# A change to a kernel

A Trainium2 kernel in Tile. Each change is traced through the code before it is run; then its result is given, and at the end why.

## The inputs

From the reference program:

~~~python
D_MODEL = 1024
BATCH = 1
SEQ = 1024
DEPTH = 1
N_MIXERS = 4
QBLOCK = 128
NORM_EPS = 1e-6
NEG_BIG = -1e30
F32 = jnp.float32
DA_HEADS = 8
DA_HEAD_DIM = 64
DA_IN_WIDTH = 3 * DA_HEADS * 2 * DA_HEAD_DIM
NSA_HEADS = 16
NSA_KV_GROUPS = 2
NSA_HEAD_DIM = 64
NSA_QBLOCK = 64
CMP_BLOCK = 32
CMP_STRIDE = 16
CMP_HIDDEN = 256
SEL_BLOCK = 64
N_SELECT = 8
WINDOW = 512
NSA_IN_WIDTH = NSA_HEADS * NSA_HEAD_DIM + 6 * NSA_KV_GROUPS * NSA_HEAD_DIM + 3 * NSA_HEADS
GDN_HEADS = 8
GDN_HEAD_DIM = 128
GDN_CHUNK = 64
GDN_IN_WIDTH = 4 * GDN_HEADS * GDN_HEAD_DIM + 2 * GDN_HEADS
CONV_WIDTH = 4
LRU_WIDTH = D_MODEL
LRU_BLOCKS = 4
LRU_C = 8.0
N_GROUPS = 4
EXPERTS_PER_GROUP = 4
N_EXPERTS = N_GROUPS * EXPERTS_PER_GROUP
TOP_K_IN_GROUP = 2
D_EXPERT = 512
kernel_name = 'hybrid_interleaved_diffattn_nsa_gdn_rglru_hmoe'
~~~

The reference program's inputs, by name, type and shape:

~~~text
x: float32 [1, 1024, 1024]
norm_mix: float32 [1, 1024]
norm_ffn: float32 [1, 1024]
da_w_in: float32 [1, 1024, 3072]
da_q_norm: float32 [1, 64]
da_k_norm: float32 [1, 64]
da_lambda_q1: float32 [1, 64]
da_lambda_k1: float32 [1, 64]
da_lambda_q2: float32 [1, 64]
da_lambda_k2: float32 [1, 64]
da_subln: float32 [1, 128]
da_w_out: float32 [1, 1024, 1024]
nsa_w_in: float32 [0, 1024, 1840]
nsa_q_norm: float32 [0, 64]
nsa_k_norm: float32 [0, 3, 64]
nsa_cmp_pos: float32 [0, 2, 32, 64]
nsa_cmp_w1: float32 [0, 2, 2048, 256]
nsa_cmp_w2: float32 [0, 2, 256, 64]
nsa_w_out: float32 [0, 1024, 1024]
gdn_w_in: float32 [0, 1024, 4112]
gdn_conv_w: float32 [0, 4, 3072]
gdn_a_log: float32 [0, 8]
gdn_dt_bias: float32 [0, 8]
gdn_out_norm: float32 [0, 128]
gdn_w_out: float32 [0, 1024, 1024]
lru_w_in: float32 [0, 1024, 2048]
lru_conv_w: float32 [0, 4, 1024]
lru_conv_b: float32 [0, 1024]
lru_w_a: float32 [0, 4, 256, 256]
lru_b_a: float32 [0, 1024]
lru_w_x: float32 [0, 4, 256, 256]
lru_b_x: float32 [0, 1024]
lru_lambda: float32 [0, 1024]
lru_w_out: float32 [0, 1024, 1024]
moe_w_group: float32 [1, 1024, 4]
moe_b_group: float32 [1, 4]
moe_w_router: float32 [1, 1024, 16]
moe_b_router: float32 [1, 16]
moe_w_gate: float32 [1, 16, 1024, 512]
moe_w_up: float32 [1, 16, 1024, 512]
moe_w_down: float32 [1, 16, 512, 1024]
~~~

## The kernel

This version passes the check below. Parts that the changes do not touch are left out, as marked.

~~~python
from contextlib import ExitStack
import concourse.bass as bass
import concourse.tile as tile
from concourse import mybir
from concourse._compat import with_exitstack
F32 = mybir.dt.float32
F32R = mybir.dt.float32r
BF = mybir.dt.bfloat16
I32 = mybir.dt.int32
AF = mybir.ActivationFunctionType
OP = mybir.AluOpType
AX = mybir.AxisListType
PSUM = bass.MemoryType.PSUM
DRAM = bass.MemoryType.DRAM
T = 1024
D = 1024
H = 8
NT = T // 128
NK = D // 128
LAMBDA_INIT = 0.2
EPS = 1e-6
NE = 16
FE = 512
CAP = 140
REM = CAP - 128
XW = D + NE
RSQRT_MAGIC = 0x5F3759DF
@with_exitstack
def trunk_layer_kernel(ctx, tc, a, out):
    nc = tc.nc
    vec, act, pool, pe, sp = nc.vector, nc.scalar, nc.gpsimd, nc.tensor, nc.sync
    ctx.enter_context(tc.manual_schedule())
    cst = ctx.enter_context(tc.tile_pool(name="cst", bufs=1))
    dram = ctx.enter_context(tc.tile_pool(name="dram", bufs=1, space=DRAM))
    def f(ap):
        return ap.bitcast(F32)
    uid = [0]
    def rsqrt(src, n, pl, tag, eng=None, bufs=2):
        eng = eng or pool
        t = pl.tile([128, 2, n], F32, name="rs_" + tag, bufs=bufs)
        y, u = t[:, 0], t[:, 1]
        eng.tensor_scalar(y.bitcast(I32), src.bitcast(I32), -0.5, float(RSQRT_MAGIC), op0=OP.mult, op1=OP.add)
        for _ in range(3):
            eng.tensor_mul(u, y, y)
            if eng is pool:
                eng.tensor_mul(u, u, src)
                eng.tensor_scalar(u, u, -0.5, 1.5, op0=OP.mult, op1=OP.add)
                eng.tensor_mul(y, y, u)
            else:
# ... lines 50 to 55 stand in the diff
                       base=0, channel_multiplier=-1)
    o_dram = dram.tile([H - 2, 128, T], F32, name="o_dram")
    xn_dram = dram.tile([T, XW], F32, name="xn_dram")
    xin = a["x"].rearrange("b (t p) d -> (b t) p d", p=128)
    w_in = a["da_w_in"].rearrange("o (c p) (s h e) -> p (o c) s h e", p=128, s=3, h=H)
    big = ctx.enter_context(tc.tile_pool(name="big", bufs=1))
    wp = ctx.enter_context(tc.tile_pool(name="wp", bufs=11))
    def big_tile(shape, dt, name, apart=False):
        return big.tile(shape, dt, name=name, tag="b8x" if apart else "b8", bufs=2 if apart else 6)
    def w_tile(shape, dt, name):
        return wp.tile(shape, dt, name=name, tag="w")
    rt = ctx.enter_context(tc.tile_pool(name="rt", bufs=1))
    wr = rt.tile([128, NK, 20], F32, name="wr")
    b20 = rt.tile([128, 20], F32, name="b20")
    gcol = rt.tile([128, NK], F32, name="gcol")
    ramp = rt.tile([128, 4], F32, name="ramp")
# ... lines 72 to 77 stand in the diff
    thr = rt.tile([128, 8], F32, name="thr")
    rank1 = rt.tile([128, NT, NE], F32, name="rank1")
    cnt1 = rt.tile([128, NE], F32, name="cnt1")
    ia = rt.tile([128, NE, 4], F32, name="ia")
    ir = rt.tile([128, 4, 4], F32, name="ir")
    gidx = rt.tile([128, NE + 4], I32, name="gidx")
    sidx = rt.tile([128, NE + 4], I32, name="sidx")
    nround = rt.tile([128, 1], I32, name="nround")
    def routing_constants():
        with nc.allow_non_contiguous_dma(reason="small vectors"):
            sp.dma_start(gcol, a["norm_ffn"].rearrange("o (c p) -> p (o c)", p=128))
            sp.dma_start(wr[:, :, 0:4], a["moe_w_group"].rearrange("o (c p) g -> p (o c) g", p=128))
            sp.dma_start(wr[:, :, 4:20], a["moe_w_router"].rearrange("o (c p) g -> p (o c) g", p=128))
            for n, lo, k in (("moe_b_group", 0, 4), ("moe_b_router", 4, 16)):
                sp.dma_start(b20[:, lo:lo + k], bass.AP(tensor=a[n].tensor, offset=a[n].offset,
                                                          ap=[[0, 128], [1, k]]))
        pool.tensor_mul(wr, wr, gcol[:, :, None].to_broadcast([128, NK, 20]))
# ... lines 95 to 100 stand in the diff
        pool.memset(ones, 1.0)
        pool.affine_select(before, ones, pattern=[[1, 128]], compare_op=OP.is_gt, fill=0.0,
                           base=0, channel_multiplier=-1)
        pool.memset(rmask, 1.0)
        pool.affine_select(rmask, rmask, pattern=[[-REM, 4]], compare_op=OP.is_ge, fill=0.0,
                           base=0, channel_multiplier=1)
        pool.affine_select(rmask, rmask, pattern=[[REM, 4]], compare_op=OP.is_ge, fill=0.0,
                           base=REM - 1, channel_multiplier=-1)
        pool.iota(tokp[:, :, 0], pattern=[[1, NT]], base=0, channel_multiplier=0, **imp)
        pool.iota(tokp[:, :, 1], pattern=[[0, NT]], base=0, channel_multiplier=1, **imp)
        pool.memset(tokp[:, :, 2:4], 1.0)
        pool.memset(cnt1, 1.0)
    order = [4 * j + b for b in range(4) for j in range(4)]
    FIRST, REST = order[:2], (range(1, 4), range(5, NE))
    def index_masks(t):
        pm = w_tile([128, NE * CAP], BF, "pm")
        def main(e):
            vec.tensor_scalar(pm[:, e * 128:e * 128 + 128], slot1[:, :128], rank1[:, t, e:e + 1], None,
                              op0=OP.is_equal)
        def rem():
            vec.tensor_tensor(pm[:, NE * 128:].rearrange("p (b j s) -> p b j s", b=4, j=4),
                              slot1[:, None, None, 128:].to_broadcast([128, 4, 4, REM]),
                              rank1[:, t].rearrange("p (j b) -> p b j", b=4)[:, :, :, None].to_broadcast([128, 4, 4, REM]),
                              op=OP.is_equal)
        return pm, [lambda e=e: main(e) for e in FIRST] + [rem] + [lambda e=e: main(e) for r in REST for e in r]
    def index_add(t, pm, ps_pool, tag, first, part=None, bufs=1):
        ps = ps_pool.tile([128, NE + 4, 4], F32, name="ix", tag=tag, bufs=bufs)
        parts = {None: [range(NE)], 0: [range(e, e + 1) for e in FIRST], 1: REST}[part]
# ... lines 129 to 131 left out
        if part != 1:
            for b in range(4):
                m = NE * 128 + b * 4 * REM
                pe.matmul(ps[:4 * REM, NE + b], lhsT=pm[:, m:m + 4 * REM], rhs=tokp[:, t], start=True, stop=True)
        if first:
            vec.tensor_copy(ia, ps[:, :NE])
            vec.tensor_copy(ir[:4 * REM], ps[:4 * REM, NE:])
            return
        for r in parts:
            es = slice(r[0], r[-1] + 1)
            vec.tensor_add(ia[:, es], ps[:, es], ia[:, es])
        if part != 1:
            vec.tensor_add(ir[:4 * REM], ps[:4 * REM, NE:], ir[:4 * REM])
    def gather_index(lo, hi):
        src, p = (ia[:, lo:hi], 128) if hi <= NE else (ir, 4 * REM)
        u = rt.tile([128, NE], F32, name="ixu", bufs=2)[:p, :hi - lo]
        vec.scalar_tensor_tensor(u, src[:p, :, 0], 128.0, src[:p, :, 1], op0=OP.mult, op1=OP.add)
        vec.tensor_copy(gidx[:p, lo:hi], u)
    def scatter_index():
        for p, lo, n, src in ((128, 0, NE, ia), (4 * REM, NE, 4, ir)):
            u = rt.tile([128, 2, NE], F32, name="ixs", bufs=2)
            tok, d = u[:p, 0, :n], u[:p, 1, :n]
            vec.scalar_tensor_tensor(tok, src[:p, :, 0], 128.0, src[:p, :, 1], op0=OP.mult, op1=OP.add)
            vec.tensor_scalar(d, src[:p, :, 2], dump[:p, 1:2], dump[:p, 0:1], op0=OP.mult, op1=OP.add)
# ... lines 156 to 158 left out
    psS = es_ps.enter_context(tc.tile_pool(name="psS", bufs=2, space=PSUM))
    psQ = es_ps.enter_context(tc.tile_pool(name="psQ", bufs=1, space=PSUM))
    att = es_att.enter_context(tc.tile_pool(name="att", bufs=1))
    bias = att.tile([128, T], F32, name="bias")
    pool.iota(bias, pattern=[[1, T]], base=-(T - 128), channel_multiplier=-1,
              allow_small_or_imprecise_dtypes=True)
    pool.affine_select(bias, bias, pattern=[[-1, T]], compare_op=OP.is_ge, fill=-1e30,
                       base=T - 128, channel_multiplier=1)
# ... lines 167 to 177 left out
    def split_w(h, c):
# ... lines 179 to 184 left out
        act.activation(wh, r, AF.Copy, scale=g)
        vec.scalar_tensor_tensor(wl, r, g, f(wh), op0=OP.mult, op1=OP.subtract)
    xt, RX = {}, {}
    def load_x(t):
        xt[t] = w_tile([128, D], F32, "xraw")
        sp.dma_start(xt[t], xin[t])
    def norm_x(tiles, eng):
        n = len(tiles)
        ss = att.tile([128, 2], F32, name="ssx", bufs=2)[:, :n]
        for i, t in enumerate(tiles):
            sq = att.tile([128, D], F32, name="sqx", tag="pdT", bufs=2)
            act.activation(sq, xt[t], AF.Square, accum_out=ss[:, i:i + 1])
        eng.tensor_scalar(ss, ss, 1.0 / D, EPS, op0=OP.mult, op1=OP.add)
        r = rsqrt(ss, n, att, f"x{n}", eng, 8)
        for i, t in enumerate(tiles):
            RX[t] = r[:, i:i + 1]
    def transpose_x(t):
        x = xt[t]
        hT[t] = big_tile([128, 2, NK, 128], F32R, "hT", t < 2)
        both = []
        if t % 2 and t < 4:
            p8 = psS.tile([128, NK, 128], F32, name="tp8", tag="sc")
        for g in range(2):
            ps = p8[:, 4 * g:4 * g + 4] if t % 2 and t < 4 else psQ.tile([128, 4, 128], F32, name="tp", bufs=2)
# ... lines 209 to 212 left out
        for ps, hh, hl in both:
            act.activation(hh, ps, AF.Copy)
        for ps, hh, hl in both:
            vec.tensor_sub(hl, ps, f(hh))
    gm8 = att.tile([NK, 128], F32, name="gm8")
    sp.dma_start(gm8, a["norm_mix"].rearrange("o (c p) -> (o c) p", p=128))
    gm = att.tile([128, NK], F32, name="gm")
# ... lines 220 to 224 left out
    for al in ALS:
        for c in range(2):
            other = slice(64 * (1 - c), 64 * (2 - c))
            vec.tensor_scalar(al[other, c], ident[other, None, :].to_broadcast([64, 2, 128]), 0.0, None, op0=OP.mult)
    QK, SS = {}, {}
    LEAD = 4
    def qkv(h, t, part):
        if part == 0:
            if h == 0 and t < LEAD and t % 2:
                qkv.ps = psQ.tile([128, 384], F32, name="qkv", tag="po", bufs=1)
            elif (8 * h + t >= LEAD and (t - LEAD) % NT in (0, 2)):
                qkv.ps = psS.tile([128, 384], F32, name="qkv", tag="sc")
            else:
                qkv.ps = psQ.tile([128, 384], F32, name="qkv", tag="qkv", bufs=1)
        ps = qkv.ps
# ... lines 240 to 243 left out
        if part == 1:
            rs = RX[t]
# ... lines 246 to 249 left out
            act.activation(qk.rearrange("p a b -> p (a b)"), ps[:, :256], AF.Copy, scale=rs)
            v = att.tile([128, 2, 128], F32R, name="vHL", bufs=13)
            vb = att.tile([128, 128], BF, name="vb", bufs=13)
            VV[h, t] = v, vb
            act.activation(v[:, 0], ps[:, 256:], AF.Copy, scale=rs)
            vec.scalar_tensor_tensor(v[:, 1], ps[:, 256:], rs, f(v[:, 0]), op0=OP.mult, op1=OP.subtract)
            sq = att.tile([128, 4, 64], F32, name="sqk")
            act.activation(sq.rearrange("p a b -> p (a b)"), qk.rearrange("p a b -> p (a b)"), AF.Square)
            vec.tensor_reduce(SS[h, t // 2][:, t % 2], sq, axis=AX.X, op=OP.add)
            act.activation(vb, f(v[:, 0]), AF.Copy)
    QN = {}
    def qk_norm(h, p):
        ss = SS.pop((h, p)).rearrange("p a b -> p (a b)")
        pool.tensor_scalar(ss, ss, 1.0 / 64, EPS, op0=OP.mult, op1=OP.add)
        rs = rsqrt(ss, 8, att, "qk").rearrange("p (a b) -> p a b", a=2)
# ... lines 265 to 267 left out
        for j in range(2):
            pool.tensor_mul(qn[:, j], qk[:, j], rs[:, j][:, :, None].to_broadcast([128, 4, 64]))
    def qk_transpose(h, p):
# ... lines 271 to 276 left out
        q, k = (psQ.tile([128, 2, 128], F32, name="tp", bufs=2) for _ in range(2))
# ... lines 278 to 283 left out
        half = slice(0, 64), slice(64, 128)
        def kmt(part, c):
            return km[part, c, 2 * p * 128:(2 * p + 2) * 128].rearrange("p (j n) -> p j n", j=2)
        for c, (a, b) in enumerate((half, half[::-1])):
            act.activation(kmt(a, c), k[a], AF.Copy)
        for c, (a, b) in enumerate((half, half[::-1])):
            act.activation(ahp[a, c], q[a], AF.Copy, scale=gq[a, 0:1])
        for c, (a, b) in enumerate((half, half[::-1])):
            vec.tensor_sub(kmt(b, c), k[a], f(kmt(a, c)))
        for c, (a, b) in enumerate((half, half[::-1])):
            vec.scalar_tensor_tensor(alp[a, c], q[a], gq[a, 0:1], f(ahp[a, c]), op0=OP.mult, op1=OP.subtract)
            act.activation(ahp[b, c], f(ahp[a, c]), AF.Copy)
    S, SC, PDT, OU, SM = {}, {}, {}, {}, {}
    def scores(h, t):
# ... lines 298 to 302 left out
        if h not in SM:
            SM[h] = att.tile([128, NT, 4], F32, name="sm", bufs=2)
        sm = SM[h][:, t]
        nm = att.tile([128, 2], F32, name="nm", bufs=2)
        tiles = []
        for c in range(2):
            if n == 2 or c == 0:
                p2 = psS.tile([128, 2, 512], F32, name="sc")
            ps = p2 if n == 2 else p2[:, c:c + 1]
            tiles.append(ps)
            for k in range(n):
                ks = slice(k * wc, (k + 1) * wc)
# ... lines 315 to 317 left out
    def biased(h, t, c):
        st, sm, nm, tiles, n, wc, w = SC[h, t]
        sv = st[c][:, :w].rearrange("p (n w) -> p n w", n=n)
        bv = bias[:, T - w:].rearrange("p (n w) -> p n w", n=n)
        vec.tensor_tensor_reduce(sv, tiles[c][:, :n, :wc], bv, -1.0, 3e38, OP.add, OP.min, nm[:, c:c + 1])
    def expo(h, t, c):
        st, sm, nm, tiles, n, wc, w = SC[h, t]
        act.activation(st[c][:, :w], st[c][:, :w], AF.Exp, scale=-1.0, bias=nm[:, c:c + 1],
                       accum_out=sm[:, c:c + 1])
    def combine(h, t):
        st, sm, nm, tiles, n, wc, w = SC.pop((h, t))
        vec.reciprocal(sm[:, 2:3], sm[:, 1:2])
        vec.scalar_tensor_tensor(sm[:, 3:4], sm[:, 0:1], nlam, sm[:, 2:3], op0=OP.mult, op1=OP.mult)
        vec.scalar_tensor_tensor(st[0][:, :w], st[1][:, :w], sm[:, 3:4], st[0][:, :w],
                                 op0=OP.mult, op1=OP.add)
    def pd_transpose(h, t):
        st = S.pop((h, t))
        ph = att.tile([128, NT, 128], F32R, name="pdH", tag="pdT", bufs=2)
        pl = att.tile([128, NT, 128], BF, name="pdL", bufs=2)
        PDT[h, t] = ph, pl
        for g in range(0, t + 1, 4):
            n = min(4, t + 1 - g)
            ps = psQ.tile([128, 4, 128], F32, name="tp", tag="po" if t < 4 else "tp", bufs=1 if t < 4 else 2)
            for k in range(n):
                pe.transpose(ps[:, k], st[:, (g + k) * 128:(g + k + 1) * 128], ident)
            act.activation(ph[:, g:g + n], ps[:, :n], AF.Copy)
            vec.tensor_sub(pl[:, g:g + n], ps[:, :n], f(ph[:, g:g + n]))
    def pv(h, t):
        if h not in OU:
            OU[h] = {}, att.tile([128, NT], F32, name="sso", bufs=2)
# ... lines 348 to 351 left out
        ps = psQ.tile([128, 2, 128], F32, name="po", bufs=1)
# ... lines 353 to 364 left out
        vec.tensor_reduce(o, ps.rearrange("p a b -> p b a"), axis=AX.X, op=OP.add)
# ... lines 366 to 368 left out
    def o_norm(h):
        ou, sso = OU[h]
        sm = SM.pop(h)
        e = att.tile([128, 2, NT], F32, name="epso")
        pool.tensor_mul(e[:, 0], sm[:, :, 0], sm[:, :, 0])
        pool.tensor_scalar(e[:, 0], e[:, 0], EPS, None, op0=OP.mult)
        pool.tensor_scalar(e[:, 1], sso, 1.0 / 128, None, op0=OP.mult)
        pool.tensor_add(e[:, 0], e[:, 0], e[:, 1])
        r = rsqrt(e[:, 0], NT, att, "o")
        for g in range(2):
            pool.tensor_mul(ou[g], ou[g], r[:, 4 * g:4 * g + 4, None].to_broadcast([128, 4, 128]))
    def o_transpose(h):
        ou, sso = OU.pop(h)
        oT = att.tile([128, T], F32, name="oT")
        for g in range(2):
            ps = psQ.tile([128, 4, 128], F32, name="tp", bufs=2)
            for k in range(4):
                pe.transpose(ps[:, k], ou[g][:, k], ident)
            act.activation(oT[:, 512 * g:512 * g + 512], ps.rearrange("p a b -> p (a b)"), AF.Copy,
                           scale=sub08)
# ... lines 389 to 391 left out
    wo, ot, xr, ORAW = {}, {}, {}, {}
    w_out = a["da_w_out"].rearrange("o (c p) d -> p (o c) d", p=128)
    o_view = o_dram.rearrange("h e t -> e h t")
    def load_gain():
        R["gain"] = w_tile([128, D], F32, "gffn")
        g = a["norm_ffn"]
        sp.dma_start(R["gain"], bass.AP(tensor=g.tensor, offset=g.offset, ap=[[0, 128], [1, D]]))
# ... lines 399 to 402 left out
    def split_wout(k):
        wo[k] = big_tile([128, 2, 2, 512], F32R, "wo", k < 2)
        r = wo.pop(("r", k))
        act.activation(wo[k][:, 0], r, AF.Copy)
        (pool if k == NK - 1 else vec).tensor_sub(wo[k][:, 1], r, f(wo[k][:, 0]))
# ... lines 408 to 410 left out
    def load_res(t):
        xr[t] = w_tile([128, D], F32, "xres")
        sp.dma_start(xr[t], xin[t])
    def prep_o(t):
# ... lines 415 to 417 left out
        for dst, src in ((slice(0, H - 2), r), (slice(H - 2, H - 1), ON[H - 2][:, None, t * 128:(t + 1) * 128])):
            act.activation(oh[:, dst], src, AF.Copy)
            vec.tensor_sub(ol[:, dst], src, f(oh[:, dst]))
        ot[t] = oh, ol
    def o_norm1(t):
# ... lines 423 to 426 left out
        pool.tensor_scalar(e[:, 0:1], e[:, 0:1], EPS, None, op0=OP.mult)
        pool.tensor_scalar(e[:, 1:2], sso[:, t:t + 1], 1.0 / 128, None, op0=OP.mult)
        pool.tensor_add(e[:, 0:1], e[:, 0:1], e[:, 1:2])
        r = rsqrt(e[:, 0:1], 1, att, "o1")
        o = ou[t // 4][:, t % 4]
        pool.tensor_scalar(o, o, r, None, op0=OP.mult)
    def o_transpose1(t):
        ou, sso = OU[H - 1]
        oh, ol = ot[t]
        ps = psQ.tile([128, 4, 128], F32, name="tp", bufs=2)
        pe.transpose(ps[:, 0], ou[t // 4][:, t % 4], ident)
        act.activation(oh[:, H - 1], ps[:, 0], AF.Copy, scale=sub08)
        vec.scalar_tensor_tensor(ol[:, H - 1], ps[:, 0], sub08, f(oh[:, H - 1]),
                                 op0=OP.mult, op1=OP.subtract)
    def out_proj(t, half, c0=0, c1=NK):
        if c0 == 0:
            if t < 4 or half == 0:
                out_proj.ps = psQ.tile([128, 512], F32, name="op", tag="qkv", bufs=1)
            else:
                out_proj.ps = psS.tile([128, 512], F32, name="op", tag="sc")
        ps = out_proj.ps
        oh, ol = ot[t]
        hs = slice(512 * half, 512 * half + 512)
        for c in range(c0, c1):
            for o, w in ((oh, 0), (oh, 1), (ol, 0)):
                pe.matmul(ps, lhsT=o[:, c], rhs=wo[4 * half + c // 2][:, w, c % 2],
                          start=(c == 0 and o is oh and w == 0), stop=(c == NK - 1 and o is ol))
        if c1 == NK:
            vec.tensor_add(xr[t][:, hs], ps, xr[t][:, hs])
    R = {}
    def square(t, half=None):
        if t not in R:
            R[t] = w_tile([128, XW], F32, "xn"), rt.tile([128, 2], F32, name="ss2", bufs=2)
        xn, ss = R[t]
        cs, k = (slice(0, D), 0) if half is None else (slice(512 * half, 512 * half + 512), half)
        junk = xn[:, cs] if half is None else R["T", t][0][:, 4:].rearrange("p a b -> p (a b)")
        act.activation(junk, xr[t][:, cs], AF.Square, accum_out=ss[:, k:k + 1])
    def residual(t):
        ot.pop(t)
        x2 = xr[t]
        sp.dma_start(out[t * 128:(t + 1) * 128], x2)
        if t == 0:
            sp.dma_start(out[T:], x2)
        square(t)
# ... lines 471 to 479 stand in the diff
                xT = att.tile([128, NK, 128], F32, name="x2T", tag="pdT", bufs=2)
            else:
                xT = w_tile([128, NK, 128], F32, "x2T")
            R["T", t] = xT, psS.tile([128, NK, 128], F32, name="tp8", tag="sc")
        xT, ps = R["T", t]
        for k in range(4 * halves[0], 4 * halves[-1] + 4):
            pe.transpose(ps[:, k], xr[t][:, k * 128:(k + 1) * 128], ident)
        for g in halves:
            act.activation(xT[:, 4 * g:4 * g + 4], ps[:, 4 * g:4 * g + 4], AF.Copy)
    def logits(t, c0=0, c1=NK):
        if c0 == 0:
            R["l", t] = psQ.tile([128, 32], F32, name="lg", tag="tp", bufs=2)
        for c in range(c0, c1):
            pe.matmul(R["l", t][:, :20], lhsT=R["T", t][0][:, c], rhs=wr[:, c], start=(c == 0), stop=(c == NK - 1))
    fill = []
    class Interleaved:
        def __getattr__(self, name):
            def call(*args, **kw):
                r = getattr(nc.vector, name)(*args, **kw)
                if fill:
                    fill.pop(0)()
                return r
            return call
    def flush():
        while fill:
            fill.pop(0)()
    def route(t):
        if t >= 0:
            logits(t)
# ... lines 509 to 518 stand in the diff
        x2, ps = xr.pop(t), R.pop(("l", t))
# ... lines 520 to 577 stand in the diff
        pe.matmul(ps[:, :16], lhsT=before, rhs=sv, start=True, stop=True)
        pe.matmul(ps[:, 16:], lhsT=ones, rhs=sv, start=True, stop=True)
        r = rt.tile([128, NE], F32, name="rk1", bufs=2)
        vec.tensor_add(r, ps[:, :16], cnt1)
        vec.tensor_mul(rank1[:, t], r, sv)
        vec.tensor_add(cnt1, ps[:, 16:], cnt1)
        R["pm", t], todo = index_masks(t)
        fill.extend(todo)
    def route_i(t, part=None, tag="po"):
        index_add(t, R["pm", t], psQ, tag, t == 0, part, 2 if tag == "tp" else 1)
    def load_params():
        load_params.lqk = lqk = w_tile([128, 4, 64], F32, "lqk")
        with nc.allow_non_contiguous_dma(reason="small vectors"):
            for i, n in enumerate(("da_lambda_q1", "da_lambda_k1", "da_lambda_q2", "da_lambda_k2")):
                sp.dma_start(lqk[:, i], bass.AP(tensor=a[n].tensor, offset=a[n].offset, ap=[[0, 128], [1, 64]]))
            for i, n in enumerate(("da_q_norm", "da_k_norm")):
                for s in range(2):
                    sp.dma_start(gq[64 * s:64 * s + 64, i:i + 1], a[n].rearrange("o d -> d o"))
            sp.dma_start(sub08, a["da_subln"].rearrange("o d -> d o"))
    def lambda_and_gains():
        ld = att.tile([128, 2], F32, name="ld")
        lqk = load_params.lqk
        lj = w_tile([128, 64], F32, "lj")
        for i in range(2):
            vec.tensor_tensor_reduce(lj, lqk[:, 2 * i], lqk[:, 2 * i + 1], 1.0, 0.0, OP.mult, OP.add, ld[:, i:i + 1])
        act.activation(ld, ld, AF.Exp)
        vec.scalar_tensor_tensor(nlam, ld[:, 1:2], -LAMBDA_INIT, ld[:, 0:1], op0=OP.add, op1=OP.subtract)
        vec.scalar_tensor_tensor(gq[:, 0:1], gq[:, 0:1], 0.125, gq[:, 1:2], op0=OP.mult, op1=OP.mult)
        vec.tensor_scalar(sub08, sub08, 1.0 - LAMBDA_INIT, None, op0=OP.mult)
# ... lines 607 to 612 left out
    ps = psQ.tile([128, 4, 128], F32, name="tp", bufs=2)
    for _ in range(8):
        pe.matmul(ps[:, 1], lhsT=ident, rhs=ident, start=True, stop=True)
    pe.transpose(ps[:, 0, :NK], gm8, ident[:NK, :NK])
    vec.tensor_copy(gm, ps[:, 0, :NK])
    transpose_x(0)
    for c in range(NK):
        split_w(0, c)
    norm_x([0, 1], pool)
    def on(f_, g, *args):
        if 0 <= g < NT * H:
            f_(g // NT, g % NT, *args)
    def on1(f_, t, *args):
        if 0 <= t < NT:
            f_(t, *args)
    E0, LATE = NT * H - LEAD, 5
    def more_tokens(q):
        if q + 2 < NT:
# ... lines 631 to 633 left out
            if q + 5 < NT:
                load_x(q + 5)
    def crossings(g, h, t):
        if g % 2 and 0 <= g + 1 < NT * H:
            qk_transpose((g + 1) // NT, (g + 1) % NT // 2)
        if t == 4 and 0 < h < H - 1:
            o_transpose(h - 1)
    for g in range(-LEAD, E0 + LATE):
        h, t = divmod(g, NT)
        q = g + LEAD
        e = g - E0
        if t == 0 and 0 <= h < H:
            vec.tensor_scalar(bias, bias, 0.5, None, op0=OP.mult)
# ... lines 647 to 654 left out
        on(qkv, q, 0)
# ... lines 656 to 669 left out
        if 0 < e + NT < NT - 1:
            c = e + NT - 1
            split_wout(c)
            if c + 4 < NK:
# ... lines 674 to 692 left out
        on(qkv, q, 1)
# ... lines 694 to 696 left out
        if q % 2 and q < NT * H:
            qk_norm(q // NT, q % NT // 2)
# ... lines 699 to 713 left out
        if g == E0 - NT - 1:
            load_gain()
            for c in range(4):
                load_wout(c)
        if e == -1:
            for c in (NK - 2, NK - 1):
                split_wout(c)
            o_transpose1(0)
            load_o(1)
            load_res(0)
        on1(o_norm1, g - 1 - NT * (H - 1))
    def late(e):
        out_proj(e, 0, 0, 4)
        route_x(e - 1)
        route_i(e - 3, None, "tp")
        route_r(e - 2)
        flush()
        if e == LATE:
            prep_o(e + 1)
            o_transpose1(e + 1)
            load_o(e + 2)
        if e + 1 < NT:
            load_res(e + 1)
        out_proj(e, 0, 4, NK)
        route(e - 1)
        out_proj(e, 1)
# ... lines 740 to 745 stand in the diff
        route_r(t - 2)
        flush()
        out_proj(t, 0, 4, NK)
        start(0)
        route(t - 1)
        start(1)
        out_proj(t, 1, 0, 4)
# ... lines 753 to 763 stand in the diff
        route_x(t, (1,))
        logits(t, 4)
# ... lines 766 to 773 stand in the diff
        del fill[3:]
        route_b(t, lambda: start(4))
# ... lines 776 to 781 stand in the diff
            fill.pop(0)()
        route_i(t, 0)
        for e in FIRST:
# ... lines 785 to 797 stand in the diff
                gather_index(r[0], r[-1] + 1)
            scatter_index()
        es_ps.close()
        return other_experts
    late(LATE)
    prep_o(LATE + 2)
    o_transpose1(LATE + 2)
    es_att.close()
    wg = a["moe_w_gate"].rearrange("o e (p c) f -> p (o e) c f", p=128)
    wu = a["moe_w_up"].rearrange("o e (p c) f -> p (o e) c f", p=128)
    wd = a["moe_w_down"].rearrange("o e (c p) d -> p (o e) c d", p=128)
    def moe_round(index):
        with ExitStack() as es:
            mo = es.enter_context(tc.tile_pool(name="mo", bufs=1))
            tiles = [(0, 0), (0, 1)]
            for n in range(NE - 1):
                tiles += [(n, 2), (n, 3), (n + 1, 0), (n + 1, 1), (n, 4), (n, 5)]
            tiles[-2:-2] = [(NE - 1, 2), (NE - 1, 3)]
            tiles += [(NE - 1, 4), (NE - 1, 5)]
            LA, NR = 4, 8
            raw, full, WH, WL, X, Y, HX, XR, YR = {}, {}, {}, {}, {}, {}, {}, {}, {}
            def load(g, queue=sp):
                if g >= len(tiles):
                    return
                n, k = tiles[g]
                e = order[n]
                src = wd[:, e, :, 512 * (k - 4):512 * (k - 4) + 512] if k >= 4 else \
                    (wg, wu)[k // 2][:, e, 4 * (k % 2):4 * (k % 2) + 4]
                if g == NR - 1:
                    raw[g] = [w_tile([128, 2, 512], F32, "raw") for _ in range(2)]
                    for i, r in enumerate(raw[g]):
                        sp.dma_start(r, src[:, 2 * i:2 * i + 2])
                    return
                if (g - (g >= NR)) % (NR - 1) < 5:
                    r = mo.tile([128, 4, 512], F32, name="raw", bufs=5)
                else:
                    r = big_tile([128, 4, 512], F32, "raw", True)
                queue.dma_start(r, src)
                raw[g] = r[:, :2], r[:, 2:]
                full[g] = r
            def split_h(g):
                if g < len(tiles):
                    WH[g] = big_tile([128, 4, 512], F32R, "mH")
                    if g in full:
                        act.activation(WH[g], full[g], AF.Copy)
                        return
                    for i, r in enumerate(raw[g]):
                        act.activation(WH[g][:, 2 * i:2 * i + 2], r, AF.Copy)
            def split_l(g):
                if g < len(tiles):
                    WL[g] = mo.tile([128, 4, 512], BF, name="mL", bufs=4)
                    if g in full:
                        vec.tensor_sub(WL[g], full[g], f(WH[g]))
                        return
                    for i, r in enumerate(raw[g]):
                        vec.tensor_sub(WL[g][:, 2 * i:2 * i + 2], r, f(WH[g])[:, 2 * i:2 * i + 2])
            def gather(n):
                e = order[n]
                x = w_tile([128, XW], F32, "xg")
                pool.indirect_dma_start(out=x, out_offset=None, in_=xn_dram[:, :],
                                        in_offset=bass.IndirectOffsetOnAxis(ap=gidx[:, e:e + 1], axis=0))
                X["g", n] = x
            def gather_rem(b):
                x = w_tile([128, XW], F32, "xgr")
                pool.indirect_dma_start(out=x[:4 * REM], out_offset=None, in_=xn_dram[:, :],
                                        in_offset=bass.IndirectOffsetOnAxis(ap=gidx[:4 * REM, NE + b:NE + b + 1], axis=0))
                X["gr", b] = x
            def xpose_rem(b):
                x = X["gr", b]
                if b == 0:
                    p = ps.tile([128, NK, 4 * REM], F32, name="tp0", tag="gu", bufs=3)
                else:
                    p = ps.tile([128, NK, 4 * REM], F32, name="tp", bufs=2)
                for c in range(NK):
                    pe.transpose(p[:, c], x[:4 * REM, c * 128:(c + 1) * 128], ident[:4 * REM, :4 * REM])
                xr = mo.tile([128, NK, 4 * REM], F32, name="xr")
                act.activation(xr, p, AF.Copy)
                cr = mo.tile([128, 5], F32, name="cr", bufs=2)
                vec.tensor_tensor_reduce(cr[:4 * REM, :4], x[:4 * REM, D + b::4], rmask[:4 * REM], 1.0, 0.0,
                                         OP.mult, OP.add, cr[:4 * REM, 4:5])
                XR[b] = xr, cr
            def xpose(n):
                x = X["g", n]
                xT = mo.tile([128, NK, 2, CAP], F32R, name="xT", bufs=2)
                xb = mo.tile([128, NK, CAP], BF, name="xb", bufs=2)
# ... lines 883 to 888 left out
                def main():
                    for g in range(2):
                        gs = slice(4 * g, 4 * g + 4)
                        act.activation(xT[:, gs, 0, :128], tp[g], AF.Copy)
                        vec.tensor_sub(xT[:, gs, 1, :128], tp[g], f(xT[:, gs, 0, :128]))
                def rem():
                    b, j = divmod(n, 4)
                    r = XR[b][0][:, :, REM * j:REM * j + REM]
                    act.activation(xT[:, :, 0, 128:], r, AF.Copy)
                    vec.tensor_sub(xT[:, :, 1, 128:], r, f(xT[:, :, 0, 128:]))
                    vec.tensor_copy(xb, f(xT[:, :, 0]))
                    X["T", n] = xT, xb
# ... lines 901 to 922 left out
            def results():
                return [ps.tile([128, 2, 512], F32, name="gu", bufs=3) for _ in range(2)]
# ... lines 925 to 927 left out
            def prepare(g):
# ... lines 929 to 934 left out
                while done_l[0] <= g + lead:
                    split_l(done_l[0])
                    load(done_l[0] + NR)
# ... lines 938 to 948 left out
            def gate(n, behind=None):
                def silu():
                    GT[n] = []
                    for p in sums(res):
                        gt = mo.tile([128, 2, CAP], F32, name="gt", bufs=2)
                        vec.tensor_reduce(gt, p, axis=AX.X, op=OP.add)
                        act.activation(gt, gt, AF.Silu)
                        GT[n].append(gt)
                xT, xb = X["T", n]
                res = results()
                half(res, xT, xb, 0, NK, behind)
                half(res, xT, xb, 4, NK, silu)
            def up(n, first, second):
                def hidden():
                    if b:
                        b()
                    HX[n] = hx, hb = w_tile([128, 4, 2, CAP], F32R, "hx"), mo.tile([128, 4, CAP], BF, name="hb", bufs=2)
                    for i, p in enumerate(sums(res)):
                        ut = mo.tile([128, 2, CAP], F32, name="ut", bufs=2)
                        qs = slice(2 * i, 2 * i + 2)
                        vec.tensor_reduce(ut, p, axis=AX.X, op=OP.add)
                        vec.tensor_mul(ut, GT[n][i], ut)
                        act.activation(hx[:, qs, 0], ut, AF.Copy)
                        act.activation(hb[:, qs], f(hx[:, qs, 0]), AF.Copy)
                        vec.tensor_sub(hx[:, qs, 1], ut, f(hx[:, qs, 0]))
                xT, xb = X["T", n]
                res = results()
                a_ = first() if first else ()
                half(res, xT, xb, 0, NK, lambda: [do() for do in a_])
                b = second() if second else None
                half(res, xT, xb, 4, NK, hidden)
            def down(n, q, first=None):
                def out_():
                    if a_:
                        a_()
                    for i, p in enumerate(sums(res)):
                        yl = mo.tile([128, 2, CAP], F32, name="yl", tag="ut", bufs=2)
                        act.activation(yl, p[:, :, :, 1], AF.Copy)
                        vec.tensor_add(Y[n][:, 4 * q + 2 * i:4 * q + 2 * i + 2], p[:, :, :, 0], yl)
                if q == 0:
                    Y[n] = w_tile([128, NK, CAP], F32, "yT")
# ... lines 990 to 992 left out
            def finish(n):
                b, j = divmod(n, 4)
                y = Y.pop(n)
                if j == 0:
                    YR[b] = mo.tile([128, NK, 4, REM], F32, name="yr", bufs=2)
                act.activation(YR[b][:, :, j], y[:, :, 128:], AF.Copy)
                return add(lambda c: y[:, c, :128], 128, order[n], X["g", n][:, D + order[n]:D + order[n] + 1])
            def finish_rem(b):
                yr = YR.pop(b)
                return add(lambda c: yr[:, c].rearrange("p a b -> p (a b)"), 4 * REM, NE + b, XR[b][1][:4 * REM, 4:5])
            def add(part, m, col, cw):
# ... lines 1004 to 1008 left out
                def rest():
                    yo = w_tile([128, D], F32, "yo")
                    for g in range(2):
                        act.activation(yo[:m, 512 * g:512 * g + 512], tp[g][:m].rearrange("p a b -> p (a b)"), AF.Copy,
                                       scale=cw)
                    pool.indirect_dma_start(out=out[:, :], out_offset=bass.IndirectOffsetOnAxis(ap=sidx[:m, col:col + 1], axis=0),
                                            in_=yo[:m], in_offset=None, compute_op=OP.add)
                return rest
            def start(part):
                if part == 0:
                    split_h(0)
                    for g in range(5, NR):
                        load(g)
                elif part == 1:
                    pass
                elif part == 2:
                    split_l(0)
                elif part == 3:
                    split_h(1)
                elif part == 4:
                    load(0 + NR)
                elif part == 5:
                    for g in range(2, 5):
                        split_h(g)
                else:
                    gather(0)
                    gather_rem(0)
                    gather(1)
# ... lines 1037 to 1043 stand in the diff
            load(1 + NR, act)
            xpose_rem(0)
            warm = ps.tile([128, 128], F32, name="warm", tag="gu", bufs=3)
# ... lines 1047 to 1052 stand in the diff
            def after(n):
                if n in (5, 9, NE - 2):
                    finish_rem((n - 1) // 4 - 1)()
                if n % 4 == 2 and n + 2 < NE:
                    xpose_rem(n // 4 + 1)
            gate(0, lambda: rest(ps) if rest else None)
            for n in range(NE - 1):
                if n + 2 < NE:
                    gather(n + 2)
                    if n % 4 == 1 and n + 3 < NE:
                        gather_rem((n + 3) // 4)
                up(n, lambda: xpose(n + 1), (lambda: finish(n - 1)) if n else None)
                gate(n + 1)
                if n == NE - 2:
                    up(NE - 1, None, None)
                down(n, 0)
                after(n)
                down(n, 1)
            n = NE - 1
            down(n, 0, lambda: finish(n - 1))
            down(n, 1)
            finish(n)()
            finish_rem(n // 4)()
    def general_rounds():
        mx = rt.tile([128, 10], F32, name="mx")
        vec.tensor_reduce(mx[:, 0:1], cnt1, axis=AX.X, op=OP.max)
        vec.tensor_scalar(mx[:, 1:9], thr, 1.0, mx[:, 0:1], op0=OP.add, op1=OP.is_lt)
        vec.tensor_reduce(mx[:, 9:10], mx[:, 1:9], axis=AX.X, op=OP.add)
        vec.tensor_copy(nround, mx[:, 9:10])
        n = nc.values_load(nround[0:1, 0:1], min_val=0, max_val=8)
        with tc.For_i(0, n):
            vec.tensor_scalar(rank1, rank1, -float(CAP), None, op0=OP.add)
            moe_round(next_index)
    def next_index(start):
        with tc.tile_pool(name="psi", bufs=1, space=PSUM) as psi:
            for t in range(NT):
# ... lines 1089 to 1092 left out
        gather_index(0, NE)
        gather_index(NE, NE + 4)
# ... lines 1095 to 1097 left out
    def first_index(start):
        for e in range(LATE + 1, NT - 1):
# ... lines 1100 to 1106 left out
def kernel(**inputs):
# ... lines 1108 to 1116 left out
    out = nc.dram_tensor("out_0_dram", (T + 128, D), F32, kind="ExternalOutput").ap()
# ... lines 1118 to 1120 left out
    return r.results[0]["out_0_dram"][:T].reshape(1, T, D)
~~~

## The check

Each version is built for the chip and then run in the instruction-level simulator with its race detector on. The run must end, and the outputs must be finite and agree with the reference within bounds. A version can fail by a data race, a semaphore race, a deadlock, NaN or inf, wrong values, a read of memory that it has not written, or a refusal by the build. The simulator fills memory that was never written with NaN and refuses most reads of bytes that still belong to an earlier tile. Tile gives a tile its slot at its first write; tiles of one tag take their slots in the order in which the code first writes them, while other ready work may be reordered; a deadlock over slots is found when the kernel is built.

## Change 1, to the kernel above

~~~diff
--- before.py
+++ after.py
@@ -50,6 +50,15 @@
                 eng.scalar_tensor_tensor(u, u, -0.5, src, op0=OP.mult, op1=OP.mult)
                 eng.scalar_tensor_tensor(y, u, 1.5, y, op0=OP.add, op1=OP.mult)
         return y
+    def rsqrt_half(h):
+        t = rt.tile([128, 2], F32, name="rs_h")
+        y, u = t[:, 0:1], t[:, 1:2]
+        vec.tensor_scalar(y.bitcast(I32), h.bitcast(I32), -0.5, float(RSQRT_MAGIC - (1 << 22) - (1 << 30)),
+                          op0=OP.mult, op1=OP.add)
+        for _ in range(3):
+            vec.scalar_tensor_tensor(u, y, h, y, op0=OP.mult, op1=OP.mult)
+            vec.scalar_tensor_tensor(y, u, 1.5, y, op0=OP.add, op1=OP.mult)
+        return y
     ident = cst.tile([128, 128], F32, name="ident")
     pool.memset(ident, 0.0)
     pool.affine_select(ident, ident, pattern=[[1, 128]], compare_op=OP.not_equal, fill=1.0,
@@ -72,6 +81,7 @@
     before = rt.tile([128, 128], BF, name="before")
     ones = rt.tile([128, 128], BF, name="ones")
     slot1 = rt.tile([128, CAP], BF, name="slot1")
+    iota16 = rt.tile([128, NE], F32, name="iota16")
     tokp = rt.tile([128, NT, 4], BF, name="tokp")
     dump = rt.tile([128, 2], F32, name="dump")
     rmask = rt.tile([128, 4], F32, name="rmask")
@@ -95,6 +105,7 @@
         imp = dict(allow_small_or_imprecise_dtypes=True)
         pool.iota(ramp, pattern=[[-1, 4]], base=4, channel_multiplier=0, **imp)
         pool.iota(thr, pattern=[[CAP, 8]], base=CAP, channel_multiplier=0, **imp)
+        pool.iota(iota16, pattern=[[1, NE]], base=0, channel_multiplier=0, **imp)
         pool.iota(slot1, pattern=[[1, CAP]], base=1, channel_multiplier=0, **imp)
         pool.iota(dump[:, 0:1], pattern=[[0, 1]], base=T, channel_multiplier=1, **imp)
         pool.iota(dump[:, 1:2], pattern=[[0, 1]], base=-T, channel_multiplier=-1, **imp)
@@ -471,9 +482,13 @@
         xn, ss = R[t]
         pool.tensor_scalar(ss[:, 0:1], ss[:, 0:1], 1.0 / D, EPS, op0=OP.mult, op1=OP.add)
         R[t] = xn, rsqrt(ss[:, 0:1], 1, rt, "x2")
-    def times_gain(t, x, q):
-        pool.tensor_mul(R[t][0][:, :D].rearrange("p (c q) -> p c q", q=128)[:, :, q], x[:, :, q],
-                        R["gain"].rearrange("p (q c) -> p c q", c=NK)[:, :, q])
+    def times_gain(t, x, q, scale=None):
+        dst = R[t][0][:, :D].rearrange("p (c q) -> p q c", q=128)[:, q]
+        src, gain = (y.rearrange("p (q c) -> p q c", c=NK)[:, q] for y in (x, R["gain"]))
+        if scale is None:
+            vec.tensor_mul(dst, src, gain)
+        else:
+            vec.scalar_tensor_tensor(dst, src, scale, gain, op0=OP.mult, op1=OP.mult)
     def route_x(t, halves=(0, 1)):
         if 0 in halves:
             if t < 5:
@@ -509,10 +524,10 @@
             route_b(t)
         flush()
     iv = Interleaved()
-    def first_of(eq, name):
+    def others_of(eq, name):
         w = rt.tile([128, 5], F32, name=name, bufs=2)
         iv.tensor_tensor_reduce(w[:, :4], eq, ramp, 1.0, 0.0, OP.mult, OP.max, w[:, 4:5])
-        iv.tensor_scalar(w[:, :4], w[:, :4], w[:, 4:5], None, op0=OP.is_equal)
+        iv.tensor_scalar(w[:, :4], w[:, :4], w[:, 4:5], -1e30, op0=OP.not_equal, op1=OP.mult)
         return w[:, :4]
     def route_b(t, between=None):
         xn, rs = R[t]
@@ -520,58 +535,44 @@
         R.pop(("T", t))
         lg = rt.tile([128, 20], F32, name="lg", bufs=2)
         iv.scalar_tensor_tensor(lg, ps[:, :20], rs, b20, op0=OP.mult, op1=OP.add)
-        if t < NT - 1:
-            act.activation(xn[:, :D].rearrange("p (c q) -> p q c", q=128), x2.rearrange("p (q c) -> p q c", c=NK),
-                           AF.Copy, scale=rs)
-            times_gain(t, xn[:, :D].rearrange("p (c q) -> p c q", q=128), slice(0, 128))
-        else:
+        if t == NT - 1:
             act.activation(xn[:, :D], xn[:, :D], AF.Copy, scale=rs)
             sp.dma_start(xn_dram[t * 128:(t + 1) * 128, :D], xn[:, :D])
             between()
-        l16 = lg[:, 4:].rearrange("p (g e) -> p g e", g=4)
         s = rt.tile([128, 8], F32, name="rs", bufs=2)
         e4 = rt.tile([128, 4], F32, name="e4", bufs=2)
         eq = rt.tile([128, 4], F32, name="eq", bufs=2)
-        m = rt.tile([128, 4, 4], F32, name="mx4", bufs=2)
-        k = rt.tile([128, 4, 4, 4], F32, name="k16", bufs=2)
-        o1, o2, l2, c = (k[:, i] for i in range(4))
-        sel = rt.tile([128, 4, 4], BF, name="sel", bufs=2)
-        rampb = ramp[:, None, :].to_broadcast([128, 4, 4])
-        def wide(x):
-            return x[:, :, None].to_broadcast([128, 4, 4])
+        lm = rt.tile([128, 4, 4], F32, name="lm", bufs=2)
+        m8 = rt.tile([128, 8], F32, name="m8", bufs=2)
+        i8 = rt.tile([128, 8], mybir.dt.uint32, name="i8", bufs=2)
+        i2 = rt.tile([128, 2], F32, name="i2", bufs=2)
+        k = rt.tile([128, 2, NE], F32, name="k16", bufs=2)
+        o1, c2 = k[:, 0], k[:, 1]
+        sel = rt.tile([128, NE], BF, name="sel", bufs=2)
         iv.tensor_reduce(s[:, 0:1], lg[:, :4], axis=AX.X, op=OP.max, negate=True)
-        iv.tensor_reduce(m[:, 0], l16, axis=AX.X, op=OP.max)
         act.activation(e4, lg[:, :4], AF.Exp, bias=s[:, 0:1], accum_out=s[:, 1:2])
         iv.tensor_scalar(eq, lg[:, :4], s[:, 0:1], 0.0, op0=OP.add, op1=OP.is_equal)
-        iv.tensor_tensor(o1, l16, wide(m[:, 0]), op=OP.is_equal)
-        og = first_of(eq, "og")
-        iv.tensor_mul(o1, o1, rampb)
-        iv.tensor_reduce(m[:, 1], o1, axis=AX.X, op=OP.max)
-        iv.tensor_tensor(o1, o1, wide(m[:, 1]), op=OP.is_equal)
-        iv.scalar_tensor_tensor(l2, o1, -1e30, l16, op0=OP.mult, op1=OP.add)
-        iv.tensor_reduce(m[:, 2], l2, axis=AX.X, op=OP.max)
-        iv.tensor_tensor(o2, l2, wide(m[:, 2]), op=OP.is_equal)
-        iv.tensor_sub(m[:, 3], m[:, 2], m[:, 0])
-        iv.tensor_mul(o2, o2, rampb)
-        iv.tensor_tensor_reduce(e4, og, m[:, 3], 1.0, 0.0, OP.mult, OP.add, s[:, 3:4])
-        iv.tensor_reduce(m[:, 1], o2, axis=AX.X, op=OP.max)
-        act.activation(s[:, 4:5], s[:, 3:4], AF.Exp)
-        iv.reciprocal(s[:, 2:3], s[:, 1:2])
-        iv.tensor_tensor(o2, o2, wide(m[:, 1]), op=OP.is_equal)
-        iv.tensor_scalar(s[:, 5:6], s[:, 4:5], 1.0, None, op0=OP.add)
-        iv.tensor_add(c, o1, o2)
+        out_g = others_of(eq, "og")
+        iv.tensor_tensor(lm, lg[:, 4:].rearrange("p (g e) -> p g e", g=4),
+                         out_g[:, :, None].to_broadcast([128, 4, 4]), op=OP.add)
+        lm = lm.rearrange("p g e -> p (g e)")
+        iv.max(m8, lm)
+        iv.max_index(i8, m8, lm)
+        act.activation(s[:, 4:5], m8[:, 0:1], AF.Exp, scale=-1.0, bias=m8[:, 1:2])
+        iv.tensor_copy(i2, i8[:, :2])
+        iv.tensor_scalar(o1, iota16, i2[:, 0:1], None, op0=OP.is_equal)
+        iv.scalar_tensor_tensor(sel, iota16, i2[:, 1:2], o1, op0=OP.is_equal, op1=OP.add)
+        iv.scalar_tensor_tensor(s[:, 5:6], s[:, 4:5], 1.0, s[:, 1:2], op0=OP.add, op1=OP.mult)
         iv.reciprocal(s[:, 5:6], s[:, 5:6])
-        iv.tensor_mul(sel, c, wide(og))
-        iv.tensor_mul(s[:, 5:6], s[:, 5:6], s[:, 2:3])
         iv.tensor_mul(s[:, 6:7], s[:, 5:6], s[:, 4:5])
-        iv.tensor_scalar(c, o1, s[:, 5:6], None, op0=OP.mult)
-        iv.scalar_tensor_tensor(c, o2, s[:, 6:7], c, op0=OP.mult, op1=OP.add)
-        iv.tensor_mul(xn[:, D:].rearrange("p (g e) -> p g e", g=4), c, wide(og))
+        iv.tensor_scalar(c2, iota16, i2[:, 1:2], s[:, 6:7], op0=OP.is_equal, op1=OP.mult)
+        iv.scalar_tensor_tensor(xn[:, D:], o1, s[:, 5:6], c2, op0=OP.mult, op1=OP.add)
         if t < NT - 1:
+            times_gain(t, x2, slice(0, 128), rs)
             sp.dma_start(xn_dram[t * 128:(t + 1) * 128], xn)
         else:
             sp.dma_start(xn_dram[t * 128:(t + 1) * 128, D:], xn[:, D:])
-        R[t] = sel.rearrange("p g e -> p (g e)")
+        R[t] = sel
     def route_r(t):
         sv = R.pop(t)
         ps = psQ.tile([128, 32], F32, name="rk", tag="tp", bufs=2)
@@ -740,6 +741,10 @@
         residual(e)
     def last(start):
         t = NT - 1
+        def warm_up(n):
+            warm = psQ.tile([128, 512], F32, name="warm", tag="qkv", bufs=1)
+            for _ in range(n):
+                pe.matmul(warm, lhsT=before, rhs=ones[:, None, :].to_broadcast([128, 4, 128]), start=True, stop=True)
         out_proj(t, 0, 0, 4)
         route_x(t - 1)
         route_i(t - 3)
@@ -753,11 +758,10 @@
         route_x(t, (0,))
         square(t, 0)
         xn, ss = R[t]
-        pool.tensor_scalar(ss[:, 0:1], ss[:, 0:1], 1.0 / D, EPS, op0=OP.mult, op1=OP.add)
-        x2 = xr[t].rearrange("p (q c) -> p c q", c=NK)
+        pool.tensor_scalar(ss[:, 0:1], ss[:, 0:1], -0.5 / D, -0.5 * EPS, op0=OP.mult, op1=OP.add)
+        x2 = xr[t]
         times_gain(t, x2, slice(0, 64))
         route_i(t - 2)
-        start(2)
         out_proj(t, 1, 4, NK)
         square(t, 1)
         logits(t, 0, 4)
@@ -766,8 +770,8 @@
         ot.pop(t)
         x_sum = xr[t]
         times_gain(t, x2, slice(64, 128))
-        vec.scalar_tensor_tensor(ss[:, 1:2], ss[:, 1:2], 1.0 / D, ss[:, 0:1], op0=OP.mult, op1=OP.add)
-        R[t] = xn, rsqrt(ss[:, 1:2], 1, rt, "x2", vec)
+        vec.scalar_tensor_tensor(ss[:, 1:2], ss[:, 1:2], -0.5 / D, ss[:, 0:1], op0=OP.mult, op1=OP.add)
+        R[t] = xn, rsqrt_half(ss[:, 1:2])
         start(3)
         route_r(t - 1)
         rest = fill[3:]
@@ -776,6 +780,7 @@
         sp.dma_start(out[t * 128:(t + 1) * 128], x_sum)
         start(5)
         flush()
+        warm_up(14)
         route_i(t - 1, 0)
         route_r(t)
         for _ in range(3):
@@ -785,13 +790,13 @@
             gather_index(e, e + 1)
         gather_index(NE, NE + 4)
         start(6)
-        warm = psS.tile([128, 512], F32, name="warm", tag="sc")
-        for _ in range(9):
-            pe.matmul(warm, lhsT=before, rhs=ones[:, None, :].to_broadcast([128, 4, 128]), start=True, stop=True)
+        start(2)
+        warm_up(12)
         for do in rest:
             do()
         route_i(t - 1, 1)
         flush()
+        warm_up(8)
         def other_experts(ps_pool):
             index_add(t, R["pm", t], ps_pool, "gu", False, 1, 3)
             for r in REST:
@@ -1037,7 +1042,6 @@
             for g in range(5):
                 load(g)
             rest = index(start)
-            split_l(1)
             ps = es.enter_context(tc.tile_pool(name="psm", bufs=1, space=PSUM))
             main, rem = xpose(0)
             main()
@@ -1047,6 +1051,7 @@
             for _ in range(12):
                 pe.matmul(warm, lhsT=before, rhs=ones, start=True, stop=True)
             rem()
+            split_l(1)
             for g in (2, 3):
                 split_l(g)
                 load(g + NR)
~~~

### Trace

1. Inventory by hunk.
 - `rsqrt_half`: new fp32 `rs_h` in `rt`, six vec ops.
 - `iota16`: new [128,16] fp32 in `rt`, written by pool in `routing_constants`.
 - `times_gain`: pool to vec, with an optional `scale`.
 - `others_of`: writes -1e30 at non-chosen groups.
 - `route_b`: top two by `max`/`max_index`; new `lm, m8, i8, i2`; the act pass over xn goes for t<7.
 - `last`: `warm_up` on psQ tag `qkv`; ss becomes -x/2; `start(2)` moves from after `route_i(t - 2)` to after `start(6)`; the psS warm tile goes.
 - `moe_round`: `split_l(1)` moves from after `index(start)` to after `rem()`.

2. `rsqrt_half`. With x = mean square + EPS, h = -x/2 has signed bits b(x) - 2^23 - 2^31. Times -0.5 gives -b(x)/2 + 2^22 + 2^30. Adding `RSQRT_MAGIC - (1 << 22) - (1 << 30)` = 519526879 leaves MAGIC - b(x)/2, the usual seed. Then u = y·h·y = -x·y²/2 and y = (u+1.5)·y. The ss lines give -0.5/D·s0 - 0.5·EPS, then add -0.5/D·s1. EPS is counted once. Sound.

3. `times_gain`. Token column d = q·8 + c goes to c·128 + q, on both `src` and `gain`, as before. In `last`, `x2 = xr[t]` is now the raw tile and the rearrange is inside; slice(0,64) is columns 0..511, ready after half 0. For t<7, dst = x2·rs·gain in one operation. xn held the junk of `square`; that is an act write before a vec write on a tile, which Tile orders. All three operands are in SBUF. Closed by `times_gain(t, x2, slice(0, 128), rs)` standing before the xn_dram DMA.

4. Routing. `others_of` leaves zero at the chosen group and -1e30 elsewhere. So `lm` keeps four real logits and twelve values near -1e30, and m8[0], m8[1] are the top two of the group. Are the weights right? s4 = exp(m8[1] - m8[0]) and s5 = 1/((1+s4)·sum), where the chosen group's exponential is 1. o1·s5 + (second)·s6 equals the old result. `sel` is 0/1 in BF, in the same order g·4+e. `i8` is written by `max_index` before `tensor_copy(i2, i8[:, :2])`. `iota16` is filled in `routing_constants`. The vector page lists the match-load and find-index pair as two instructions of one input each, so it is never a two-input quadrant case. `fill` is popped only after a whole call. Nothing fails here.

5. `warm_up`. [128,512] fp32 is 2 KiB, one bank, tag `qkv`, `bufs=1`. Its earlier user is `out_proj(t, 0, ...)`, read by `vec.tensor_add` before. `out_proj(t, 1)` for t=7 takes psS. The three warm tiles are written by PE only and read by nobody, with start=True. All precede `es_ps.close()`. Closed.

6. Moved `start(2)`, which is `split_l(0)`. Who depends on it? `load` puts g in mo `raw`, `bufs=5`, when `(g - (g >= NR)) % (NR - 1) < 5`. g = 0..4 give 0..4 and fill all five slots; 5 and 6 go to b8x; 7 goes to w; g=8 gives 7%7 = 0, the sixth `raw` tile. raw[0] is freed after `split_h(0)` (act, in `start(0)`) and `split_l(0)` (vec). `route_b(t, lambda: start(4))` issues load(8) on sp before the moved `start(2)`. Does that close a cycle? Behind load(8) on sp stand the xn_dram `D:` write and the `out` write. The pool gathers wait for xn_dram, but vec reaches `split_l(0)` through route_b, route_r, the three fill pops and `gather_index`, none of which reads an sp result issued after load(8). pm(7) is first written before the gathers, and older w tiles such as pm(4) are already done. So sp stalls, vec arrives, and the slot comes free. No cycle here, only a stall.

7. Moved `split_l(1)`. The order now is: `main()`, `load(1 + NR, act)`, `xpose_rem(0)`, warm matmuls, `rem()`, `split_l(1)`. load(9) gives (9-1)%7 = 1, so it is the seventh `raw` tile. Which slots can it have? raw[0]'s slot has gone to load(8). raw[1] is released only by `vec.tensor_sub(WL[g], full[g], f(WH[g]))` of `split_l(1)`. raw[2], raw[3] and raw[4] wait for `split_l(2)` and later, which come after `split_l(1)`. So load(9) cannot start before `split_l(1)` has run.

8. What must vec do first? `rem()` holds `act.activation(xT[:, :, 0, 128:], r, AF.Copy)` and then `vec.tensor_sub(xT[:, :, 1, 128:], r, f(xT[:, :, 0, 128:]))`. The vec operation needs the act one, and r comes from `act.activation(xr, p, AF.Copy)` in `xpose_rem(0)`. Both act instructions stand behind load(9), because that DMA is issued with `queue=act`. The Trainium skill (DMA page) says DMA engines do not wait on semaphores; the wait sits on the issuing sequencer before dispatch. So the act stream stops at load(9).

9. The circle: act holds load(9) for the raw[1] slot; the slot waits for `split_l(1)` on vec; vec is at `rem`'s `tensor_sub`, waiting for act's copy behind load(9). Before the change, `split_l(1)` stood ahead of `load(1 + NR, act)`, and that broke it. Could reordering open the circle? `split_l(1)` itself is ready early (raw[1] loaded, WH[1] split in `start(3)`), so a free scheduler could lift it over `rem`. But the kernel enters `tc.manual_schedule()`, whose name suggests that each engine keeps the written order. That remains the one doubt.

10. Remaining: mL has `bufs=4`, and `split_l` 0, 1, 2, 3 fit in the same order. `rs_h`, `iota16` and the small tiles add some hundreds of bytes per partition, and `first_of`'s large k16 shrinks. No other fault found.

11. Weighing: arithmetic, routing and PSUM hold. Step 6 is a stall that resolves; steps 7 to 9 form a closed wait over a `raw` slot between act and vec, to be found when slots are given at build. The forecast is a deadlock, with the doubt that the scheduler lifts `split_l(1)`.

Verdict before the run: it deadlocks (chance of passing: 24 in 100).

### Result

The version deadlocked.

~~~text
DeadlockException: Deadlock detected!
Tile raw_8747 (needed by I-8748, InstDMACopy from kernel.py::840) is waiting for a slot of tag 'raw' (without tag= or offset=, a tile's tag is its name) of pool 'mo' (bufs=5); all of that tag's slots are held by raw_8133, raw_8135, raw_8137, raw_8139, raw_8551.
If the tiles on a line above must be live at the same time, raise bufs= for their tag or give some of them another tag.
  line 1123, in kernel: with tile.TileContext(nc) as tc:
~~~

## Trying a fix

Steps 7 to 9 found it: raw_8747 is likely load(9), raw_8551 load(8), and raw_8133 to raw_8139 raw[1] to raw[4], filling `bufs=5`. Issuing `load(1 + NR, act)` after the moved `split_l(1)` mends it and keeps the changed vector order.

~~~diff
--- before.py
+++ after.py
@@ -1046,5 +1046,4 @@
             main, rem = xpose(0)
             main()
-            load(1 + NR, act)
             xpose_rem(0)
             warm = ps.tile([128, 128], F32, name="warm", tag="gu", bufs=3)
@@ -1053,4 +1052,5 @@
             rem()
             split_l(1)
+            load(1 + NR, act)
             for g in (2, 3):
                 split_l(g)
~~~

The copies of `xpose_rem(0)` and `rem` now precede load(9) on act, so vec can reach `split_l(1)` and release raw[1]. Tiles 8, 9, 10 and 11 are still loaded in order, each after its release, and no space is added. That load(8) holds a slot shows that its own wait resolved. The remaining risk is a race or wrong value in the new routing, which the build failure would have hidden. Chance of passing: 85 in 100.

The patched version passed the check.

The run confirms that issuing load 9 after `split_l(1)` opens the wait, and that no second fault lay behind it for this check; the patched version was not run on a chip. The patch cures the order and keeps `split_l(1)` behind `rem()`. It gives up load 9's earlier place on act. By the code, calling `split_l(1)` between `main()` and the load would also open the circle, but it puts `split_l(1)` ahead of `rem()` again; that order was not run.

## Why change 1 failed

The deciding rule: a tile waits while every slot of its tag is held, as the message reports, and a slot is freed only by the last use of the tile in it. Before the change, `split_l(1)` stood ahead of `load(1 + NR, act)`, so the last read of load 1's tile depended on nothing behind that load.

On a chip. The build stops while the instructions are being ordered, so no program exists and nothing reaches a chip.

The trace in hindsight. Steps 7 to 9 decide it.

Step 1, "six vec ops": `rsqrt_half` issues seven, one seed plus two in each of three rounds. Step 10, "`first_of`'s large k16 shrinks": `k16` belongs to `route_b` and goes from 64 to 32 floats; `first_of` held only `w`.

Step 9's doubt about `manual_schedule` was a guess from its name; the result settles that `split_l(1)` was not lifted over `rem()`. Step 6's "No cycle here" is borne out: load 8, by its place in the order `raw_8551`, already held a slot in the message, and the patched version passed with `start(4)` still before `start(2)`. Its remark on older w tiles rests partly on left-out lines.

To carry over. When a change moves the last reader of a rotating tile later, or a load into its slot earlier, list the tag's holders by `bufs` and check that each load needing a freed slot does not hold up that reader. Whatever queue issues the load, check whether the reader waits, directly or through another engine, on work behind that load in the queue.
